# A change to a kernel

A Trainium2 kernel in raw Bass. Each change is traced through the code before it is run; then its result is given, and at the end why.

## The inputs

From the reference program:

~~~python
D_MODEL = 1024
BATCH = 1
SEQ = 1024
DEPTH = 1
DEC_BATCH = 8
DEC_SEQ = 1
PAST_LEN = 1024
PAGE_SIZE = 128
N_META = 16
D_RWKV = D_MODEL // 2
RWKV_HEAD = 64
H_RWKV = D_RWKV // RWKV_HEAD
LORA_DECAY = 64
LORA_A = 64
LORA_GATE = 128
D_FOX = D_MODEL // 2
FOX_HEAD = 64
H_FOX = D_FOX // FOX_HEAD
D_FF = 4 * D_MODEL
Q_BLOCK = 128
D_SHIFT = 3 * D_RWKV + LORA_DECAY + LORA_A + LORA_GATE
D_FOX_IN = 3 * D_FOX + H_FOX
D_GATES = 2 * D_MODEL
D_IN = D_SHIFT + D_FOX_IN + D_GATES
RMS_EPS = 1e-6
GN_EPS = 64e-5
kernel_name = 'rwkv7_fox_gated_hybrid_step'
~~~

The reference program's inputs, by name, type and shape:

~~~text
x_prompt: float32 [1, 1024, 1024]
x_sample: float32 [8, 1, 1024]
state_shift: float32 [1, 8, 1792]
state_wkv: float32 [1, 8, 8, 64, 64]
cache_k: float32 [1, 80, 128, 8, 64]
cache_v: float32 [1, 80, 128, 8, 64]
cache_logf: float32 [1, 80, 128, 8]
page_table: int32 [8, 8]
meta_tokens: float32 [16, 1024]
norm_mix: float32 [1, 1024]
w_in: float32 [1, 1024, 5384]
mu_shift: float32 [1, 1792]
w0: float32 [1, 512]
w_decay_up: float32 [1, 64, 512]
a0: float32 [1, 512]
w_a_up: float32 [1, 64, 512]
w_g_up: float32 [1, 128, 512]
k_k: float32 [1, 512]
k_a: float32 [1, 512]
r_k: float32 [1, 8, 64]
ln_x_w: float32 [1, 512]
ln_x_b: float32 [1, 512]
b_forget: float32 [1, 8]
w_br_rwkv: float32 [1, 512, 1024]
w_br_fox: float32 [1, 512, 1024]
w_out: float32 [1, 1024, 1024]
norm_ffn: float32 [1, 1024]
w_ffn_up: float32 [1, 1024, 4096]
w_ffn_down: float32 [1, 4096, 1024]
norm_final: float32 [1024]
~~~

## The kernel

This version passes the check below. Parts that the changes do not touch are left out, as marked.

~~~python
from contextlib import ExitStack
import numpy as np
import concourse.bass as bass
from concourse import mybir
from concourse.alu_op_type import AluOpType as ALU
F32 = mybir.dt.float32
F32R = mybir.dt.float32r
I32 = mybir.dt.int32
ACT = mybir.ActivationFunctionType
AX = mybir.AxisListType
P = 128
D = 1024
KT = D // P
# ... lines 14 to 16 left out
TT = 1050
NG, G = 3, TT // 3
# ... lines 19 to 26 left out
RW_T = 14
SCALE = HD ** -0.5
E_HALF = 0.6065306597126334
C_ID, C_ONE, C_BLK, C_SUF = 0, 128, 256, 384
# ... lines 31 to 35 left out
V_NM, V_NF, V_NL, V_MU, V_W0, V_A0, V_KK, V_KA, V_RK, V_LW, V_LB, V_EPS, V_GEPS, V_BF = (
    0, 8, 16, 24, 38, 42, 46, 50, 54, 58, 62, 66, 67, 68)
V_ALL = 70
PV_RW, PV_FOX, PV_GATE, PV_BR, PV_OUT, PV_FF = 7, 6, 8, 8, 4, 32
V_FOX0 = PV_RW
# ... lines 41 to 47 left out
SB_COLS = 56904
class Order:
    def __init__(self, eng, sem):
        self.eng, self.sem, self.base, self.n = eng, sem, 0, 0
# ... lines 52 to 63 left out
        self.sem, self.names, self.next = sem, names, 0
# ... lines 65 to 72 left out
def build(nc, A):
    with ExitStack() as ctx:
        def sem(name):
            return ctx.enter_context(nc.semaphore(name))
# ... lines 77 to 79 left out
        PS = ctx.enter_context(nc.psum_tensor("ps", [P, 8, 512], F32))
        chunk_dram = nc.dram_tensor("chunk_dram", [P, NC, 6, HP, C], F32, kind="Internal").ap()
        bg_dram = nc.dram_tensor("bg_dram", [P, 2 * HP, TT], F32, kind="Internal").ap()
        gate_dram = nc.dram_tensor("gate_dram", [2 * KT, P, TT], F32, kind="Internal").ap()
# ... lines 84 to 86 left out
        def own(name, at, *dims, dtype=F32):
            assert at + int(np.prod(dims)) <= SB_COLS
            return nc.alloc_sbuf_tensor_at(name, [P, *dims], dtype, offset=sb_at + 4 * at).ap()
        placed = 0
        def keep_tensor(name, *dims):
            nonlocal placed
            at, placed = placed, placed + -(-int(np.prod(dims)) // 8) * 8
            return own(name, at, *dims)
        cst = keep_tensor("constants", C_ALL)
        W = keep_tensor("weights", 2, D)
# ... lines 97 to 99 left out
        par = keep_tensor("params", V_ALL)
        lfT = keep_tensor("log_forget", TT)
        ht_at = placed
        HT = keep_tensor("normed", KT, TT)
        FX = keep_tensor("fox", 12, TT)
        ar = placed
        rw_end = ar + -(-RW_T * TT // 8) * 8
        arena = own("arena", ar, SB_COLS - ar)
        def view(at, *dims):
            n = int(np.prod(dims))
            assert ar <= at and at + n <= SB_COLS, (at, n)
            v = arena[:, at - ar:at - ar + n]
            if len(dims) == 2:
                v = v.rearrange("p (a b) -> p a b", a=dims[0])
            if len(dims) == 3:
                v = v.rearrange("p (a b c) -> p a b c", a=dims[0], b=dims[1])
            if len(dims) == 4:
                v = v.rearrange("p (a b c d) -> p a b c d", a=dims[0], b=dims[1], c=dims[2])
            return v
        class Region:
            def __init__(self, at, n):
                self.at, self.end = at, at + n
            def take(self, *dims):
# ... lines 123 to 125 left out
                v = view(self.at, *dims)
# ... lines 127 to 129 left out
        XT = view(ar, KT, TT)
        RW = view(ar, RW_T, TT)
        YT = view(SB_COLS - HP * TT, HP, TT)
        d_col = view(SB_COLS - HP * TT - 6 * HP * DEC, 6, HP, DEC)
        ar_end = SB_COLS - HP * TT - 6 * HP * DEC
        ident = cst[:, C_ID:C_ID + P]
        ones = cst[:, C_ONE:C_ONE + P]
        blk = cst[:, C_BLK:C_BLK + P]
        suf = cst[:, C_SUF:C_SUF + P]
        def grp(slot):
# ... lines 140 to 146 stand in the diff
        act_order, dve_order = sem("act_order"), sem("dve_order")
        out_stored, kv_stored, sh_stored = sem("out_stored"), sem("kv_stored"), sem("sh_stored")
        sp_stored = sem("sp_stored")
        sq_ready, sq_added = sem("sq_ready"), sem("sq_added")
        ssum_ready, rms_ready, h_ready = sem("ssum_ready"), sem("rms_ready"), sem("h_ready")
        sub_done, sub_read = sem("sub_done"), sem("sub_read")
        w_hi, w_split = [sem("w_hi0"), sem("w_hi1")], [sem("w_split0"), sem("w_split1")]
        h_hi, h_raw = sem("h_hi"), sem("h_raw")
# ... lines 155 to 161 stand in the diff
        WS = own("w_split", ar + 3 * KT * TT, 2, 2, D, dtype=F32R)
        def pe_unit(pe, v, s, x, nk=KT, late=True):
            pe.wait_ge(w_in[s], 16 * (v + 1))
            if not isinstance(v, int) or v > 0:
                pe.wait_ge(evac[s], v - PV_FILL if late else v)
            for k in range(nk):
                for g in range(NG):
                    last = pe.matmul(PS[:, 3 * s + g, 0:G], W[:, s, k * P:(k + 1) * P],
                                     x[:, k, g * G:(g + 1) * G], start=(k == 0), stop=(k == nk - 1))
            last.then_inc(unit_done, 1)
# ... lines 172 to 177 stand in the diff
        def pe_unit_split(pe, v, s, x, ready=None, of=FFN):
            ws, shift, filled = of
            pe.wait_ge(w_split[s], v + (shift + 1))
            if not isinstance(v, int) or v > 0:
                pe.wait_ge(evac[s], v - filled if filled else v)
            for k in range(KT):
                if ready is not None:
                    ready(k)
                for wh, xh in ((0, 0), (0, 1), (1, 0)):
                    for g in range(NG):
                        last = pe.matmul(PS[:, 3 * s + g, 0:G], ws[:, s, wh, k * P:(k + 1) * P],
                                         x[xh][:, k, g * G:(g + 1) * G], start=(k == 0 and wh + xh == 0),
                                         stop=(k == KT - 1 and wh == 1))
            last.then_inc(unit_done, 1)
        def act_split(act, v, s, of=FFN):
            act.wait_ge(w_in[s], 16 * (v + 1))
            if not isinstance(v, int) or v > 0:
                act.wait_ge(unit_done, 2 * v + s - 1)
            act.copy(of[0][:, s, 0], W[:, s]).then_inc(w_hi[s], 1)
# ... lines 197 to 202 stand in the diff
            for g in range(NG):
                last = pe.matmul(PS[:, g, 0:G], ones, sqsum[:, g * G:(g + 1) * G], start=True, stop=True)
            last.then_inc(ssum_ready, 1)
        def act_square(act, n, k, slot):
# ... lines 207 to 217 stand in the diff
            sq, sqsum, rstd = norms[n]
            dve.wait_ge(sq_ready, k + (KT * n + 1))
            if n or k:
# ... lines 221 to 231 stand in the diff
                self.left = [(s, g, k) for s in range(2) for g in range(NG) for k in range(KT)]
            def run(self, n=None):
                for s, g, k in self.left[:n]:
                    m = NG * s + g
                    if k == 0:
                        if g == 0:
                            self.pe.wait_ge(w_in[s], 16 * self.v + 16)
                        self.pe.wait_ge(sub_read, 2 * NG * self.v + (m + 1 - 2 * NG * V_FOX0))
                    last = self.pe.matmul(PS[:, 6 + m % 2, 0:G], W[:, s, k * P:(k + 1) * P],
                                          HT[:, k, g * G:(g + 1) * G], start=(k == 0), stop=(k == KT - 1))
                    if k == KT - 1:
                        last.then_inc(unit_done if g == NG - 1 else sub_done, 1)
                self.left = self.left[n:] if n is not None else []
        def act_fill(act, v, m, dst):
            s, g = divmod(m, NG)
            if g == NG - 1:
                act.wait_ge(unit_done, 2 * v + (s + 1))
            else:
                act.wait_ge(sub_done, 4 * v + (2 * s + g + 1 - 4 * V_FOX0))
            act.copy(dst, PS[:, 6 + m % 2, 0:G]).then_inc(sub_read, 1)
# ... lines 252 to 259 left out
        r_att = Region(ar, ar_end - ar)
# ... lines 261 to 269 left out
        vnat = view(ar_end - NC * 512, NC, 512)
        r_f = Region(ar_end - NC * 512 - 2 * TT, 2 * TT)
# ... lines 272 to 287 left out
        r_da = Region(r_att.at, ar_end - NC * 512 - r_att.at)
        slots = HT.rearrange("p a b -> p (a b)")
# ... lines 290 to 313 left out
        r_rw = Region(rw_end, ar_end - rw_end)
# ... lines 315 to 323 left out
        r_ch = Region(ar, ar_end - ar)
# ... lines 325 to 351 left out
        ch_dve = Steps(sem("ch_dve"), [f"scan_{p}" for p in range(HP)] + ["lm", "r", "k", "b", "a", "nat_b", "nat_v"]
                       + [f"mask_{m}{i}" for i in range(2) for m in "kb"] + ["xt_init"]
                       + [f"x_{lv}_{q}_{t}" for lv in LEVELS for q in range(2)
                          for t in (("x", "xt") if lv < N_LV - 1 else ("xt",))]
# ... lines 356 to 361 left out
        r_ds = Region(ar, ar_end - ar)
# ... lines 363 to 368 left out
        d_nat = view(r_ds.at, 6, P)
        dYn, dSQ = r_ds.take(512), r_ds.take(512)
        dst4 = r_ds.take(4, NH)
        assert r_ds.at <= ar_end - NC * 512 - 2 * TT
        BGb = view(ar_end - NC * 512 - 2 * HP * TT, 2 * HP, TT)
        assert r_da.at <= ar_end - NC * 512 - 2 * HP * TT
        sg_ready, sg_used, mg_ready = sem("sg_ready"), sem("sg_used"), sem("mg_ready")
        ff_raw, ff_hi, ff_ready, x_back = sem("ff_raw"), sem("ff_hi"), sem("ff_ready"), sem("x_back")
        MG = FX[:, HP:3 * HP, :]
        r_m = Region(ar + KT * TT, 5 * TT + 2 * TT)
# ... lines 379 to 381 left out
        RL = [norms[2][0][:, s] for s in range(2)]
        def sflat(bank, n, c0=0):
            return PS[0:C, bank:bank + 3 if bank == 0 else bank + 2, :].rearrange("p a b -> p (a b)")[:, c0:c0 + n]
        block = ctx.enter_context(nc.Block())
        @block.sync
        def _(sp):
            def load_w(v, s, wait=True):
                if wait:
                    sp.wait_ge(unit_done, 2 * v + s - 1)
                sp.dma_start(W[:, s, :], A["wu"][bass.ds(2 * v + s, 1), :, :].rearrange("o p n -> (o p) n")
                             if not isinstance(v, int) else A["wu"][2 * v + s]).then_inc(w_in[s], 16)
            def load_pairs(v0, v1):
# ... lines 394 to 410 stand in the diff
            sp.dma_start(A["o_sh"], sh_out).then_inc(sh_stored, 16)
            def keep_tile(kind, p, src):
                sp.dma_start(chunk_dram[:, :, kind, p, :], src[:, p, 0:TP].rearrange("p (c t) -> p c t", c=NC))\
                  .then_inc(prep_stored, 16)
            for p in range(HP):
                sp.wait_ge(pd, 3 * p + 3)
                for kind, src in enumerate((RW[:, 0:HP], RW[:, HP:2 * HP], RW[:, 2 * HP:3 * HP], LW, KK, BB)):
                    keep_tile(kind, p, src)
            sp.wait_ge(pa, 2 + 4 * HP)
            sp.dma_start(bg_dram, BG).then_inc(bg_stored, 16)
            def load_chunk(c):
                src = chunk_dram[:, c] if isinstance(c, int) else chunk_dram[:, bass.ds(c, 1)]\
                    .rearrange("p o a b t -> p (o a) b t")
                sp.dma_start(CH, src).then_inc(st_in, 16)
            def sp_chunk(c, gates, more):
# ... lines 426 to 429 left out
                for s in range(2):
                    if gates:
                        sp_gate(c - C_FOX, s)
                    load_w(c + (V_FOX0 + 1), s)
            def sp_gate(x, s):
                sp.wait_ge(sub_read, 2 * NG * x + (2 * NG * PV_FOX + NG * s + NG + 2))
                dst = gate_dram[2 * x + s] if isinstance(x, int) else gate_dram[bass.ds(2 * x + s, 1)]\
                    .rearrange("o p n -> (o p) n")
                sp.dma_start(dst, SGs[:, s]).then_inc(g_stored[s], 16)
# ... lines 439 to 450 left out
            sp.dma_start(A["o_sp"], St).then_inc(sp_stored, 16)
            sp.dma_start(dS.rearrange("p b h k -> p (b h k)"), A["st"]).then_inc(ds_load, 16)
# ... lines 453 to 457 left out
            def spread(dst, kind):
                for e in range(2):
                    sp.dma_start(dst[e * HD:(e + 1) * HD].rearrange("p b h k -> p (b h k)"),
                                 samp_dram[kind, e * (DEC // 2):(e + 1) * (DEC // 2), :]
                                 .rearrange("b n -> (b n)").partition_broadcast(HD)).then_inc(ds_load, 16)
            for dst, kind in ((dKK, 1), (dW, 0), (dB, 2), (dK, 3)):
                spread(dst, kind)
# ... lines 465 to 470 left out
            for s in range(2):
                sp_gate(x, s)
                load_w(x + (V_GATE0 + 1), s)
# ... lines 474 to 476 left out
            sp.dma_start(A["o_ss"], dS.rearrange("p b h k -> p (b h k)")).then_inc(out_stored, 16)
# ... lines 478 to 483 left out
            with sp.Fori(NC - C_FOX + 1, PV_GATE) as x:
                for s in range(2):
                    sp_gate(x, s)
                    load_w(x + (V_GATE0 + 1), s)
            sp.wait_ge(lf_ready, 1)
            sp.dma_start(cneg_dram, f_c[0:NH, :]).then_inc(cneg_stored, 16)
            sp.dma_start(A["o_lf"], lfT[0:NH, :]).then_inc(out_stored, 16)
            sp.dma_start(A["o_kv"], FX[:, HP:3 * HP, :]).then_inc(kv_stored, 16)
            sp.wait_ge(cneg_stored, 16)
            sp.wait_ge(ids_in, 16)
            def page_id(n, pg):
                return sp.value_load(PT_SB[0:1, bass.ds(n * NPG + pg, 1)], min_val=0, max_val=POOL - 1)
            def load_keys(n, s):
                for pg in range(NPG):
                    page = page_id(n, pg)
                    sp.dma_start(Kp[s][:, pg, :, :],
                                 A["kp"][bass.ds(page, 1), :, :, :].rearrange("o p h t -> (o p) h t"))\
                      .then_inc(kp_in[s], 16)
                    sp.dma_start(lfp[:, n, pg, :],
                                 A["vp"][bass.ds(page, 1), :, NH * HD:VW].rearrange("o p h -> (o p) h"))\
                      .then_inc(lfp_in, 16)
            def load_values(n, s):
                for pg in range(NPG):
                    page = page_id(n, pg)
                    sp.dma_start(Vp[s][:, pg, :],
                                 A["vp"][bass.ds(page, 1), :, :].rearrange("o p n -> (o p) n"))\
# ... lines 510 to 539 left out
            sp.dma_start(XT, A["xt"]).then_inc(x_back, 16)
            def gates_back(n):
                for s in range(2):
                    src = gate_dram[2 * n + s] if isinstance(n, int) else gate_dram[bass.ds(2 * n + s, 1)]\
# ... lines 544 to 546 left out
            with sp.Fori(1, KT) as n:
                sp.wait_ge(sg_ready, 2 * n)
                gates_back(n)
                load_w(n + V_BR0, 0)
                load_w(n + V_BR0, 1)
            load_pairs(V_OUT0, V_FF0 + 1)
            with sp.Fori(V_FF0 + 1, PAIRS) as v:
                for s in range(2):
                    sp.wait_ge(w_split[s], v + (PV_RW - V_FF0))
                    load_w(v, s, wait=False)
            for k in range(KT):
                sp.wait_ge(h_ready, 2 * KT + k + 1)
                sp.dma_start(A["o_y"][:, k, :], HT[:, k, :]).then_inc(out_stored, 16)
            sp.wait_ge(kv_stored, 16)
            sp.wait_ge(sp_stored, 16)
# ... lines 562 to 572 stand in the diff
            pe.wait_ge(evac[0], PV_RW)
            pe.wait_ge(evac[1], PV_RW)
            pe.wait_ge(pa, 2)
            for p in range(HP):
                for m in range(2):
                    if p:
                        pe.wait_ge(pa, 2 + 2 * p - 1 + m)
                    rows = slice(m * HD, (m + 1) * HD)
                    for g in range(NG):
                        last = pe.matmul(PS[:, 3 * m + g, 0:G], wl[rows, p * P:(p + 1) * P],
                                         RW[rows, 12, g * G:(g + 1) * G], start=True, stop=True)
                    last.then_inc(pp, 1)
            for p in range(HP):
                for m in range(2):
# ... lines 587 to 593 left out
                    for g in range(NG):
                        last = pe.matmul(PS[:, 3 * m + g, 0:G], blk, ptmp[m][:, g * G:(g + 1) * G],
                                         start=True, stop=True)
                    last.then_inc(pp, 1)
            for p in range(HP):
                if p == 0:
                    pe.wait_ge(pa, 2 + 3 * HP)
                else:
                    pe.wait_ge(pa, 2 + 3 * HP + p)
                for g in range(NG):
                    last = pe.matmul(PS[:, g, 0:G], wg[:, p * P:(p + 1) * P],
                                     RW[:, 13, g * G:(g + 1) * G], start=True, stop=True)
# ... lines 606 to 611 stand in the diff
                def wait(steps, name):
                    pe.wait_ge(steps.sem, steps.after(c, name))
                def natural(src, bank, name):
                    for p in range(HP):
                        last = pe.transpose(PS[0:C, bank, p * P:(p + 1) * P], src[:, p], ident)
                    ch_pe.done(last, name)
                def vcols(h):
                    at = h % HP * P + h // HP * HD
                    return slice(at, at + HD)
                def hrows(h):
                    return slice(h // HP * HD, (h // HP + 1) * HD)
# ... lines 623 to 732 left out
            for k in range(KT):
                for g in range(NG):
                    last = pe.matmul(PS[0:NH, g, 0:G], wf[:, k, :], HT[:, k, g * G:(g + 1) * G],
# ... lines 736 to 753 left out
            pe.wait_ge(sub_read, 2 + 2 * NG * PV_FILL)
# ... lines 755 to 758 left out
            def pe_keys(n, s):
                for pg in range(NPG):
                    for hp in range(HP):
                        at = DA_COL + pg * NH + 2 * hp
                        last = pe.matmul(PS[:, 7, at:at + 2], Kp[s][:, pg, hp, :],
                                         qbd[:, hp, bass.ds(n, 1), :].rearrange("p o h -> p (o h)"),
                                         start=True, stop=True)
                last.then_inc(kp_used, 1)
            def pe_values(n, s):
                for hp in range(HP):
                    for pg in range(NPG):
                        last = pe.matmul(PS[:, 7, DA_COL + 2 * hp:DA_COL + 2 * hp + 2], Vp[s][:, pg, hp * P:(hp + 1) * P],
                                         da_s[:, bass.ds(n, 1), pg, 2 * hp:2 * hp + 2]
# ... lines 772 to 836 left out
            for s in range(1, NPG):
                pe.matmul(bias4[:, :, 0:NPG - s, :], ones, lfp[:, :, s:NPG, :], start=False, stop=False)
            last = pe.matmul(bias4, ones[0:NH, :],
                             lfd[0:NH].unsqueeze(2).to_broadcast([NH, DEC, NPG, NH]), start=False, stop=True)
            last.then_inc(da_ready, 1)
            last = pe.matmul(PS[:, 5, 0:DEC * NH].rearrange("p (b a h) -> p a b h", b=DEC, a=HP), ones,
# ... lines 843 to 847 left out
            pe.matmul(PS[:, 4, 256:256 + DEC * NH], ones[0:DEC * NH, :], da_dg[0:DEC * NH], start=True,
                      stop=True).then_inc(da_ready, 1)
            pe.wait_ge(da_step, 5)
            pe.matmul(PS[:, 4, 384:384 + DEC * NH], ones, da_den, start=True, stop=True)\
              .then_inc(da_ready, 1)
            with pe.Fori(HP // 2, HP) as i:
                pe_pair(i, HP // 2, vp_in, pe_values)
            pe.wait_ge(da_step, 6)
            pe.wait_ge(o_done, 2)
            with pe.Fori(V_BR0, V_OUT0) as v:
                pe_unit(pe, v, 0, YT, HP)
                pe_unit(pe, v, 1, FX, HP)
            pe.wait_ge(mg_ready, KT)
            with pe.Fori(V_OUT0, V_OUT0 + PV_OUT) as v:
                pe_unit(pe, v, 0, MG)
# ... lines 863 to 869 stand in the diff
                pe_unit_split(pe, KT * c + j + V_FF0, 0, halves(HS))
                pe_unit_split(pe, KT * c + j + V_FF0, 1, halves(HS))
            def pe_down(c):
                v0 = KT * c + (V_FF0 + KT // 2)
                pe_unit_split(pe, v0, 0, halves(FS), lambda k: pe.wait_ge(ff_ready, KT * c + (k + 3)))
                pe_unit_split(pe, v0, 1, halves(FS))
                with pe.Fori(1, KT // 2) as j:
                    pe_unit_split(pe, j + v0, 0, halves(FS))
                    pe_unit_split(pe, j + v0, 1, halves(FS))
            with pe.Fori(1, KT // 2) as j:
                pe_up(0, j)
            pe_down(0)
            with pe.Fori(1, FF_CH) as c:
                with pe.Fori(0, KT // 2) as j:
                    pe_up(c, j)
                pe_down(c)
            pe.wait_ge(evac[0], PAIRS - PV_FILL)
            pe_norm(pe, 2)
# ... lines 888 to 914 stand in the diff
            for p in range(HP):
                for m, dst, par0 in ((0, LW, V_W0), (1, BB, V_A0)):
                    act.wait_ge(pp, 2 * p + m + 1)
                    act.activation(g3(dst[:, p]), grp(m), ACT.Sigmoid,
                                   bias=par[:, par0 + p:par0 + p + 1]).then_inc(pa, 1)
            for p in range(HP):
                act.wait_ge(pp, 2 * HP + 2 * p + 1)
                act.activation(g3(ptmp[0]), grp(0), ACT.Sqrt).then_inc(pa, 1)
            for p in range(HP):
                act.wait_ge(pp, 4 * HP + p + 1)
                act.copy(g3(GT[:, p]), grp(0)).then_inc(pa, 1)
            act.wait_ge(pd, 3 * HP)
            for kind, src in ((1, KK), (2, BB), (3, RW[:, HP:2 * HP]), (4, RW[:, 0:HP]), (5, RW[:, 2 * HP:3 * HP])):
                order(act.copy(d_col[:, kind], src[:, :, TP:TS]))
# ... lines 929 to 937 left out
            def gate_out(x, m):
                s, g = divmod(m, NG)
                if g == 0:
                    act.wait_ge(g_stored[s], 16 * x + 16)
                act_fill(act, x + V_GATE0, m, SGs[:, s, g * G:(g + 1) * G])
            def act_chunk(c, gates):
                def out(m):
                    if gates:
                        gate_out(c - C_FOX, m)
                    else:
                        s, g = divmod(m, NG)
                        act_fill(act, c + V_FOX0, m, FX[:, bass.ds(2 * c + s, 1), g * G:(g + 1) * G]
# ... lines 950 to 952 left out
                here = bass.ds(c * C, C)
# ... lines 954 to 956 left out
                ch_act.done(act.copy(Vc, CH[:, 2]), "v")
                wait(ch_dve, "scan_3")
                ch_act.done(act.activation(E1, Lc, ACT.Exp), "e1")
                ch_act.done(act.activation(E3, Lc, ACT.Exp, scale=-1.0), "e3")
# ... lines 961 to 965 left out
                ch_act.done(act.copy(Kn[0:C], PS[0:C, 0, :]), "nat_k")
                wait(ch_pe, "nat_a")
                ch_act.done(act.copy(An[0:C], PS[0:C, 2, :]), "nat_a")
                wait(ch_pe, "z")
                ch_act.done(act.copy(Zm[0:C], PS[0:C, 3, :]), "z")
                def quad(ap, q):
                    return ap[0:C, 4 * q:4 * q + 4].rearrange("p a b -> p (a b)")
                for q in range(2):
                    wait(ch_pe, f"x_{q}")
                    ch_act.done(act.copy(quad(Xm, q), PS[0:C, q, 0:4 * C]), f"x_{q}")
                out(2)
                for lv in LEVELS:
                    for q in range(2):
# ... lines 979 to 981 left out
                        ch_act.done(act.copy(quad(T1, q), PS[0:C, q, 0:4 * C]), f"t1_{lv}_{q}")
# ... lines 983 to 985 left out
                ch_act.done(act.copy(WT, PS[:, 0, 0:HP * C].rearrange("p (a b) -> p a b", a=HP)), "wt")
# ... lines 987 to 991 left out
                ch_act.done(act.activation(gst[0:C, 2], gst[0:C, 1], ACT.Ln, scale=1.0 / HD,
                                           bias=par[0:C, V_GEPS:V_GEPS + 1]), "ln")
                wait(ch_act, "ln")
                ch_act.done(act.activation(gst[0:C, 3], gst[0:C, 2], ACT.Exp, scale=-0.5), "rstd")
                out(5)
                wait(ch_pe, "yt")
                for p in range(HP):
                    ch_act.done(act.activation(YT[:, p, here], PS[:, 0, p * C:(p + 1) * C], ACT.Identity,
                                               scale=par[:, V_LW + p:V_LW + p + 1],
                                               bias=par[:, V_LB + p:V_LB + p + 1]), f"y_{p}")
# ... lines 1002 to 1007 left out
            act.copy(d_nat[0:HP * DEC].rearrange("p k c -> p (k c)"),
# ... lines 1009 to 1011 left out
            order(act.activation(g3(f_neg[0:NH]), PS[0:NH, 0:3, 0:G], ACT.Identity,
                                 bias=par[0:NH, V_BF:V_BF + 1]))
            order(act.activation(f_t[0:NH], f_neg[0:NH], ACT.Abs))
            order(act.activation(f_t[0:NH], f_t[0:NH], ACT.Exp, scale=-1.0))
            act.activation(f_t[0:NH], f_t[0:NH], ACT.Ln,
                           bias=cst[0:NH, C_ONE:C_ONE + 1]).then_inc(f_read, 1)
            for t in range(NC):
                act.wait_ge(vt_ready, t + 1)
                act.copy(vnat[0:C, t, :], PS[0:C, 3 + t % 2, :]).then_inc(vt_read, 1)
            with act.Fori(NC - C_FOX, PV_GATE) as x:
                for m in range(2 * NG):
                    gate_out(x, m)
            act.wait_ge(ds_var, 1)
            order(act.activation(dst4[0:DEC, 2], dst4[0:DEC, 1], ACT.Ln, scale=1.0 / HD,
                                 bias=par[0:DEC, V_GEPS:V_GEPS + 1]))
            act.activation(dst4[0:DEC, 3], dst4[0:DEC, 2], ACT.Exp, scale=-0.5).then_inc(ds_act, 1)
            act.wait_ge(ds_pe, 2)
            for p in range(HP):
                act.activation(YT[:, p, TP:TS], PS[:, 2, p * DEC:(p + 1) * DEC], ACT.Identity,
                               scale=par[:, V_LW + p:V_LW + p + 1],
                               bias=par[:, V_LB + p:V_LB + p + 1]).then_inc(ds_act, 1)
            def act_pair(i):
                def exps(j):
# ... lines 1035 to 1042 left out
                    act.activation(Pm[0:C, j % 2, 0:n], sflat(bank, n), ACT.Exp,
                                   bias=rowmax[0:C, j % 2:j % 2 + 1],
                                   accum_out=rowsum[0:C, j % 4:j % 4 + 1]).then_inc(p_ready, 1)
                def blocks(j):
                    hl, qt = tiles[j]
                    for g in range(groups[j]):
                        n = gr_before[j] + g
                        if n % 2 == 0:
# ... lines 1051 to 1055 left out
                            act.copy(PTm[0:C, j % 2, 4 * g:4 * g + m, :],
# ... lines 1057 to 1077 left out
            with act.Fori(0, PV_OUT) as j:
                for s in range(2):
                    act.wait_ge(evac[s], j + (V_OUT0 - PV_FILL + 1))
                    act_square(act, 1, 2 * j + s, s)
            act_split(act, V_FF0, 0)
            act_rms(act, 1)
            for k in range(KT):
                act.wait_ge(h_raw, k + 1)
                act.copy(HS[:, 0, k], norms[1][0][:, k % 2]).then_inc(h_hi, 1)
                if k == 2:
                    act_split(act, V_FF0, 1)
            def act_up(c):
                with act.Fori(0, KT // 2) as j:
                    for s in range(2):
                        act.wait_ge(unit_done, 2 * KT * c + 2 * j + (2 * V_FF0 + s + 1))
                        act.wait_ge(ff_ready, KT * c + 2 * j + (s + 1))
                        act.activation(g3(RL[s]), grp(s), ACT.Relu).then_inc(evac[s], 1)
                        act_split(act, KT * c + j + (V_FF0 + 1), s)
                        act.wait_ge(ff_raw, KT * c + 2 * j + (s + 1))
                        act.copy(FS[:, 0, bass.ds(2 * j + s, 1)].rearrange("p o n -> p (o n)"), RL[s])\
                           .then_inc(ff_hi, 1)
            with act.Fori(0, FF_CH - 1) as c:
                act_up(c)
                with act.Fori(0, KT // 2) as j:
                    for s in range(2):
                        act_split(act, KT * c + j + (V_FF0 + KT // 2 + 1), s)
            act_up(FF_CH - 1)
            for j in range(KT // 2):
                for s in range(2):
                    v = PAIRS - KT // 2 + j
                    act.wait_ge(evac[s], v + 1 - PV_FILL)
                    act_square(act, 2, 2 * j + s, s)
                    if v + 1 < PAIRS:
                        act_split(act, v + 1, s)
            act_rms(act, 2)
# ... lines 1113 to 1136 stand in the diff
            def mix_pair(i, more):
                for s in range(2):
# ... lines 1139 to 1147 stand in the diff
                    mix(dve.tensor_tensor(mtmp[:, TP:TS], sh_in[:, tile, :].rearrange("p o n -> p (o n)"),
                                          cut(TP, TS), ALU.subtract))
                    dve.scalar_tensor_tensor(cut(0, TT), mtmp, par[:, bass.ds(2 * i + (V_MU + s), 1)],
                                             cut(0, TT), ALU.mult, ALU.add).then_inc(mixed, 1)
                    dve.wait_ge(mixed, 2 * i + (s + 1))
# ... lines 1153 to 1160 stand in the diff
                    dve.wait_ge(pa, 10)
                order(dve.tensor_scalar(LW[:, p], LW[:, p], -E_HALF, None, ALU.mult))
                order(dve.tensor_scalar(KK[:, p], k_, par[:, V_KK + p:V_KK + p + 1], None, ALU.mult))
                dve.tensor_tensor(ptmp[0], KK[:, p], KK[:, p], ALU.mult).then_inc(pd, 1)
                order(dve.tensor_scalar(mtmp, BB[:, p], 1.0, par[:, V_KA + p:V_KA + p + 1],
                                        ALU.subtract, ALU.mult))
                order(dve.scalar_tensor_tensor(k_, mtmp, 1.0, k_, ALU.add, ALU.mult))
                dve.scalar_tensor_tensor(ptmp[1], r_, par[:, V_RK + p:V_RK + p + 1], k_, ALU.mult, ALU.mult)\
                   .then_inc(pd, 1)
                dve.wait_ge(pa, 11 + p)
                order(dve.tensor_scalar(ptmp[0], ptmp[0], 1e-12, None, ALU.max))
                order(dve.reciprocal(ptmp[0], ptmp[0]))
# ... lines 1173 to 1175 left out
                dve.tensor_tensor(g3(BON[:, p]), grp(1), g3(v_), ALU.mult).then_inc(pd, 1)
# ... lines 1177 to 1184 left out
            with dve.Fori(0, NC) as c:
# ... lines 1186 to 1192 left out
                for p in range(HP):
                    done(dve.tensor_tensor_scan(Lc[:, p], ones[:, 0:C], CH[:, 3, p], 0.0, ALU.mult, ALU.add),
                         f"scan_{p}")
                done(dve.tensor_tensor(Lm, Lc, CH[:, 3], ALU.subtract), "lm")
# ... lines 1197 to 1208 left out
                for i in range(2):
                    for m, dst, bank in (("k", MK, 4), ("b", MB, 0)):
                        wait(ch_pe, f"prod_{m}{i}")
                        done(dve.tensor_tensor(
                            dst[0:C].rearrange("p (e a) x t -> p e a (x t)", e=2)[:, :, 2 * i:2 * i + 2],
# ... lines 1214 to 1216 left out
                done(dve.tensor_tensor(XTr[0:C], ident[0:C, 0:C].unsqueeze(1).to_broadcast([C, NH, C]),
                                       Bm[0][0:C], ALU.subtract), "xt_init")
                def quad(ap, q):
                    return ap[0:C, 4 * q:4 * q + 4].rearrange("p a b -> p (a b)")
                for lv in LEVELS:
                    for q in range(2):
                        wait(ch_pe, f"t2_{lv}_{q}")
                        if lv < N_LV - 1:
                            done(dve.tensor_tensor(quad(Xm, q), quad(Xm, q), PS[0:C, 2 + q, 0:4 * C],
                                                   ALU.subtract), f"x_{lv}_{q}_x")
                        done(dve.tensor_tensor(quad(XTr, q), quad(XTr, q), PS[0:C, 4 + q, 0:4 * C],
                                               ALU.subtract), f"x_{lv}_{q}_xt")
# ... lines 1229 to 1244 left out
                done(dve.tensor_tensor(ych, y, spread4(0), ALU.subtract), "center")
# ... lines 1246 to 1252 left out
            order(dve.tensor_tensor(lfT[0:NH], lfT[0:NH], f_t[0:NH], ALU.subtract))
# ... lines 1254 to 1264 left out
            order(dve.tensor_tensor(dS, dS, dT, ALU.subtract))
# ... lines 1266 to 1278 left out
            order(dve.tensor_tensor(heads(dYn[0:DEC]), heads(dYn[0:DEC]), spread(dst4[0:DEC, 0]), ALU.subtract))
# ... lines 1280 to 1299 left out
            def move(dst, src):
                return dve.tensor_scalar(dst, src, 1.0, None, ALU.mult)
# ... lines 1302 to 1306 left out
            def dve_pair(i, first, pages_out):
# ... lines 1308 to 1327 left out
                def output(j):
                    hl, qt = tiles[j]
                    dve.wait_ge(pv_done, N_IT * i + j + 1)
                    if j + 0 in DA_AT:
                        pages_out(bass.ds(NDA * i + (DA_AT.index(j) - NDA * first), 1))
                    half = slice(hl * HD, (hl + 1) * HD)
                    move(FX[half, bass.ds(i, 1), qt * C:(qt + 1) * C].rearrange("p o n -> p (o n)"),
                         PS[half, 7, 0:C]).then_inc(o_read, 1)
                def diagonal(j):
# ... lines 1337 to 1339 left out
                    order(dve.reciprocal(rowinv[0:C, j % 2:j % 2 + 1], rowsum[0:C, j % 4:j % 4 + 1]))
# ... lines 1341 to 1344 left out
                for hl in range(2):
                    half = slice(hl * HD, (hl + 1) * HD)
                    order(dve.tensor_scalar(qa[0:HD, hl, :],
                                            FX[half, bass.ds(i, 1), 0:TP].rearrange("p o n -> p (o n)"),
                                            SCALE, None, ALU.mult))
                    ins = dve.tensor_copy(ka[0:HD, hl, :],
                                          FX[half, bass.ds(i + HP, 1), 0:TP].rearrange("p o n -> p (o n)"))
                    ins.then_inc(qk_staged, 1)
                maxes(0)
                dve.tensor_copy(vst[0:C], vnat[0:C, :, bass.ds(i * P, P)]).then_inc(v_staged, 1)
# ... lines 1355 to 1380 left out
            order(dve.tensor_tensor(da_po, da_own, da_mx, ALU.subtract))
            dve.tensor_tensor(da_s, da_s, da_mx.rearrange("p (b h) -> p b h", b=DEC).unsqueeze(2)
                              .to_broadcast([P, DEC, NPG, NH]), ALU.subtract).then_inc(da_step, 1)
# ... lines 1384 to 1388 left out
            order(dve.reciprocal(da_mx, da_mx))
# ... lines 1390 to 1403 left out
            with dve.Fori(0, KT) as n:
                for s in range(2):
                    dst = MG[:, bass.ds(n, 1), :].rearrange("p o n -> p (o n)") if s == 0 else gtmp
                    dve.wait_ge(sg_ready, 2 * n + (s + 1))
                    dve.wait_ge(unit_done, 2 * n + (2 * V_BR0 + s + 1))
                    dve.tensor_tensor(g3(dst), g3(SG[:, s]), grp(s), ALU.mult).then_inc(evac[s], 1)
                    dve.wait_ge(evac[s], n + (V_BR0 - PV_FILL + 1))
                    dve.sem_inc(sg_used, 1)
                dst = MG[:, bass.ds(n, 1), :].rearrange("p o n -> p (o n)")
                dve.tensor_tensor(dst, dst, gtmp, ALU.add).then_inc(mg_ready, 1)
                dve.wait_ge(mg_ready, n + 1)
            dve.wait_ge(x_back, 16)
            order(dve.memset(norms[1][1], 0.0))
            def residual(j, unit, s):
                dst = g3(XT[:, bass.ds(2 * j + s, 1), :].rearrange("p o n -> p (o n)"))
                dve.wait_ge(unit_done, unit)
                dve.tensor_tensor(dst, dst, grp(s), ALU.add).then_inc(evac[s], 1)
# ... lines 1421 to 1424 left out
            dve_split(dve, V_FF0, 0)
            dve_rms(dve, 1, order)
            dve.sem_inc(ff_ready, 2)
            raw = norms[1][0]
            def low_half(k):
                dve.wait_ge(h_hi, k + 1)
                dve.tensor_tensor(HS[:, 1, k], raw[:, k % 2], HS[:, 0, k], ALU.subtract).then_inc(h_ready, 1)
            for k in range(KT):
                if k >= 2:
                    dve.wait_ge(h_ready, KT + k - 1)
                normed(dve, 1, k, V_NF, raw[:, k % 2]).then_inc(h_raw, 1)
                if k:
                    low_half(k - 1)
                if k == 4:
                    dve_split(dve, V_FF0, 1)
            low_half(KT - 1)
            def dve_up(c):
                with dve.Fori(0, KT // 2) as j:
                    for s in range(2):
                        dve.wait_ge(evac[s], KT * c + j + (V_FF0 - PV_FILL + 1))
                        dve.tensor_tensor(RL[s], RL[s], RL[s], ALU.mult).then_inc(ff_raw, 1)
                        dve_split(dve, KT * c + j + (V_FF0 + 1), s)
                        dve.wait_ge(ff_hi, KT * c + 2 * j + (s + 1))
                        dst = bass.ds(2 * j + s, 1)
                        dve.tensor_tensor(FS[:, 1, dst].rearrange("p o n -> p (o n)"), RL[s],
                                          FS[:, 0, dst].rearrange("p o n -> p (o n)"),
                                          ALU.subtract).then_inc(ff_ready, 1)
# ... lines 1452 to 1454 left out
            with dve.Fori(0, FF_CH - 1) as c:
                dve_up(c)
                with dve.Fori(0, KT // 2) as j:
                    for s in range(2):
                        dve_down(c, j, s)
                        dve_split(dve, KT * c + j + (V_FF0 + KT // 2 + 1), s)
            dve_up(FF_CH - 1)
            order(dve.memset(norms[2][1], 0.0))
            for j in range(KT // 2):
                for s in range(2):
                    dve_down(FF_CH - 1, j, s)
                    dve_add_square(dve, 2, 2 * j + s, s)
                    if j + 1 < KT // 2:
                        dve_split(dve, V_FF0 + KT * FF_CH - KT // 2 + j + 1, s)
            dve_rms(dve, 2, order)
            for k in range(KT):
                normed(dve, 2, k, V_NL, HT[:, k, :]).then_inc(h_ready, 1)
# ... lines 1472 to 1506 left out
def lay_out(inp):
    import numpy as np
    f = np.float32
    x = np.concatenate([inp["meta_tokens"], inp["x_prompt"][0], inp["x_sample"][:, 0],
                        np.zeros((TT - TS, D), f)])
    xt = x.T.reshape(KT, P, TT).transpose(1, 0, 2)
# ... lines 1513 to 1516 left out
    gr, gf = _tiles(w_g[:, :D]), _tiles(w_g[:, D:])
    pad = np.zeros((KT, P, D - NH * HD), f)
    br = np.concatenate([_tiles(inp["w_br_rwkv"][0]), pad], 2)
    bf = np.concatenate([_tiles(inp["w_br_fox"][0]), pad], 2)
    gates = np.stack([gr, gf], 1).reshape(2 * KT, P, D)
    branches = np.stack([br, bf], 1).reshape(2 * KT, P, D)
    up = _tiles(inp["w_ffn_up"][0])
    ff = []
    for c in range(FF_CH):
        ff += [up[c * KT:(c + 1) * KT], _tiles(inp["w_ffn_down"][0][c * D:(c + 1) * D])]
# ... lines 1527 to 1531 left out
    par = np.concatenate([cols(inp["norm_mix"][0]), cols(inp["norm_ffn"][0]), cols(inp["norm_final"]),
# ... lines 1533 to 1540 left out
    return {"xt": xt, "wu": wu, "cst": _constants(), "par": par,
# ... lines 1542 to 1546 left out
def give_back(o):
    y = o["o_y"].transpose(2, 1, 0).reshape(TT, D)
# ... lines 1549 to 1551 left out
    sp = o["o_sp"].reshape(2, HD, HP, HD).transpose(2, 0, 3, 1).reshape(NH, HD, HD)
# ... lines 1553 to 1572 left out
~~~

## The check

Each version is built for the chip and then run in the instruction-level simulator with its race detector on. The run must end, and the outputs must be finite and agree with the reference within bounds. A version can fail by a data race, a semaphore race, a deadlock, NaN or inf, wrong values, a read of memory that it has not written, or a refusal by the build. The simulator fills memory that was never written with NaN and refuses most reads of bytes that still belong to an earlier tile.

## Change 1, to the kernel above

~~~diff
--- before.py
+++ after.py
@@ -140,7 +140,8 @@
             return PS[:, 3 * slot:3 * slot + 3, 0:G]
         def g3(ap):
             return ap.rearrange("p (g n) -> p g n", g=NG)
-        consts_in, x_in = sem("consts_in"), sem("x_in")
+        consts_in, par_in = sem("consts_in"), sem("par_in")
+        x_in = [sem(f"x_in{k}") for k in range(KT)]
         w_in = [sem("w_in0"), sem("w_in1")]
         unit_done = sem("unit_done")
         evac = [sem("evac0"), sem("evac1")]
@@ -155,7 +156,7 @@
         norms = []
         for n in range(2):
             norms.append((own(f"squares{n}", ar + KT * TT, 2, TT), view(ar + (KT + 2) * TT, TT),
-                          view(ar + (KT + 3) * TT, TT)))
+                          view(ar_end - TT if n == 0 else ar + (KT + 3) * TT, TT)))
         norms.append((own("squares2", ht_at + 2 * KT * TT, 2, TT), FX[:, 10, :], FX[:, 11, :]))
         HS = own("h_split", ht_at, 2, KT, TT, dtype=F32R)
         FS = own("ff_split", ar + KT * TT, 2, KT, TT, dtype=F32R)
@@ -172,6 +173,7 @@
         H0 = [own("h0_high", ht_at + KT * TT, KT, TT, dtype=F32R), own("h0_low", rw_end, KT, TT, dtype=F32R)]
         WS0 = own("w0_split", ht_at + 2 * KT * TT, 2, 2, D, dtype=F32R)
         h0_hi, h0_ready = sem("h0_hi"), sem("h0_ready")
+        H0_words = own("h0_high_words", ht_at + KT * TT, KT, TT)
         RWKV, FFN = (WS0, 0, 0), (WS, PV_RW - V_FF0, PV_FILL)
         def halves(x):
             return x[:, 0], x[:, 1]
@@ -197,6 +199,19 @@
         def dve_split(dve, v, s, of=FFN):
             dve.wait_ge(w_hi[s], v + (of[1] + 1))
             dve.tensor_tensor(of[0][:, s, 1], W[:, s], of[0][:, s, 0], ALU.subtract).then_inc(w_split[s], 1)
+        def pe_norm0(pe):
+            pe.wait_ge(sq_added, KT)
+            pe.wait_ge(consts_in, 64)
+            for g in range(NG):
+                if g == 2:
+                    pe.wait_ge(rms_ready, 1)
+                pe.matmul(PS[:, 6 + g % 2, 0:G], ones, norms[0][1][:, g * G:(g + 1) * G], start=True,
+                          stop=True).then_inc(ssum_ready, 1)
+        def act_rms0(act):
+            for g in range(NG):
+                act.wait_ge(ssum_ready, g + 1)
+                act.activation(norms[0][2][:, g * G:(g + 1) * G], PS[:, 6 + g % 2, 0:G], ACT.Sqrt, scale=1.0 / D,
+                               bias=par[:, V_EPS:V_EPS + 1]).then_inc(rms_ready, 1)
         def pe_norm(pe, n):
             sqsum = norms[n][1]
             pe.wait_ge(sq_added, KT * (n + 1))
@@ -207,11 +222,11 @@
             if n or k >= 2:
                 act.wait_ge(sq_added, k + (KT * n - 1))
             act.activation(norms[n][0][:, slot],
-                           XT[:, k, :] if isinstance(k, int) else
+                           (XT if n else HT)[:, k, :] if isinstance(k, int) else
                            XT[:, bass.ds(k, 1), :].rearrange("p o n -> p (o n)"), ACT.Square)\
                .then_inc(sq_ready, 1)
         def act_rms(act, n):
-            act.wait_ge(ssum_ready, n + 1)
+            act.wait_ge(ssum_ready, n + NG)
             act.activation(g3(norms[n][2]), grp(0), ACT.Sqrt, scale=1.0 / D,
                            bias=par[:, V_EPS:V_EPS + 1]).then_inc(rms_ready, 1)
         def dve_add_square(dve, n, k, slot):
@@ -221,11 +236,15 @@
                 dve.wait_ge(sq_added, k + KT * n)
             dve.tensor_tensor(sqsum, sqsum, sq[:, slot], ALU.add).then_inc(sq_added, 1)
         def dve_rms(dve, n, order):
-            dve.wait_ge(rms_ready, n + 1)
+            dve.wait_ge(rms_ready, n + NG)
             order(dve.reciprocal(norms[n][2], norms[n][2]))
         def normed(dve, n, k, gain, dst):
             return dve.scalar_tensor_tensor(dst, XT[:, k, :], par[:, gain + k:gain + k + 1], norms[n][2],
                                             ALU.mult, ALU.mult)
+        def normed0(dve, k):
+            h = HT[:, k, :] if isinstance(k, int) else HT[:, bass.ds(k, 1), :].rearrange("p o n -> p (o n)")
+            gain = par[:, V_NM + k:V_NM + k + 1] if isinstance(k, int) else par[:, bass.ds(k + V_NM, 1)]
+            dve.scalar_tensor_tensor(h, h, gain, norms[0][2], ALU.mult, ALU.mult).then_inc(h_ready, 1)
         class Filler:
             def __init__(self, pe, v):
                 self.pe, self.v = pe, v
@@ -394,17 +413,16 @@
                 with sp.Fori(v0, v1) as v:
                     load_w(v, 0)
                     load_w(v, 1)
-            for n in range(4):
-                sp.dma_start(XT[:, 2 * n:2 * n + 2, :], A["xt"][:, 2 * n:2 * n + 2, :]).then_inc(x_in, 16)
+            sp.dma_start(par, A["par"]).then_inc(par_in, 16)
+            for k in range(KT):
+                sp.dma_start(HT[:, k, :], A["xt"][:, k, :]).then_inc(x_in[k], 16)
+                if k in (0, 3):
+                    load_w(0, k // 3, wait=False)
             sp.dma_start(cst, A["cst"]).then_inc(consts_in, 16)
-            sp.dma_start(par, A["par"]).then_inc(consts_in, 16)
-            load_w(0, 0, wait=False)
-            load_w(0, 1, wait=False)
             sp.dma_start(wf, A["wf"]).then_inc(consts_in, 16)
             sp.dma_start(wl, A["wl"]).then_inc(consts_in, 16)
             sp.dma_start(wg, A["wg"]).then_inc(consts_in, 16)
             sp.dma_start(PT_SB[:, :], A["page_table"]).then_inc(ids_in, 16)
-            sp.wait_ge(h_ready, KT)
             sp.dma_start(sh_in, A["sh"]).then_inc(lora_in, 16)
             load_pairs(1, V_FOX0 + 1)
             sp.wait_ge(mixed, RW_T)
@@ -562,11 +580,11 @@
             sp.wait_ge(out_stored, 16 * (2 + KT))
         @block.tensor
         def _(pe):
-            pe.wait_ge(consts_in, 80)
-            pe_norm(pe, 0)
-            pe.wait_ge(rms_ready, 1)
+            def sum_at(k):
+                if k == 5:
+                    pe_norm0(pe)
             pe_unit_split(pe, 0, 0, H0, lambda k: pe.wait_ge(h0_ready, k + 1), of=RWKV)
-            pe_unit_split(pe, 0, 1, H0, of=RWKV)
+            pe_unit_split(pe, 0, 1, H0, sum_at, of=RWKV)
             with pe.Fori(1, PV_RW) as v:
                 pe_unit_split(pe, v, 0, H0, of=RWKV)
                 pe_unit_split(pe, v, 1, H0, of=RWKV)
@@ -606,6 +624,7 @@
                 last.then_inc(pp, 1)
             pe.wait_ge(pd, 3 * HP)
             pe.wait_ge(pa, 2 + 4 * HP)
+            pe.wait_ge(h_ready, KT)
             pe.sem_inc(ch_pe.sem, 1)
             def pe_chunk(c):
                 fill = Filler(pe, c + V_FOX0)
@@ -863,7 +882,7 @@
                 pe_unit(pe, v, 1, MG)
             pe.wait_ge(evac[0], V_FF0 - PV_FILL)
             pe_norm(pe, 1)
-            pe.wait_ge(rms_ready, 2)
+            pe.wait_ge(rms_ready, 1 + NG)
             pe_unit_split(pe, V_FF0, 0, halves(HS), lambda k: pe.wait_ge(h_ready, KT + 1 + k))
             pe_unit_split(pe, V_FF0, 1, halves(HS))
             def pe_up(c, j):
@@ -888,27 +907,18 @@
         @block.scalar
         def _(act):
             order = Order(act, act_order)
-            act.wait_ge(consts_in, 80)
-            act.wait_ge(x_in, 64)
+            act.wait_ge(par_in, 16)
             for k in range(KT):
+                act.wait_ge(x_in[k], 16)
+                act.activation(H0[0][:, k], HT[:, k, :], ACT.Identity,
+                               scale=par[:, V_NM + k:V_NM + k + 1]).then_inc(h0_hi, 1)
+                if k in (0, 3):
+                    act_split(act, 0, k // 3, of=RWKV)
                 act_square(act, 0, k, k % 2)
-            act_split(act, 0, 0, of=RWKV)
-            act_rms(act, 0)
-            for k in range(KT):
-                act.wait_ge(h_ready, k + 1)
-                act.copy(H0[0][:, k], HT[:, k, :]).then_inc(h0_hi, 1)
-                if k == 2:
-                    act_split(act, 0, 1, of=RWKV)
-            def keep(v, s, dst):
-                act.wait_ge(unit_done, 2 * v + s + 1)
-                act.copy(g3(dst), grp(s)).then_inc(evac[s], 1)
-            act.wait_ge(h_ready, KT)
+            act_rms0(act)
             with act.Fori(0, PV_RW - 1) as v:
                 for s in range(2):
-                    keep(v, s, RW[:, bass.ds(2 * v + s, 1), :].rearrange("p o n -> p (o n)"))
                     act_split(act, v + 1, s, of=RWKV)
-            for s in range(2):
-                keep(PV_RW - 1, s, RW[:, 2 * PV_RW - 2 + s, :])
             act.wait_ge(mixed, RW_T)
             act.activation(RW[0:HD, 12, :], RW[0:HD, 12, :], ACT.Tanh).then_inc(pa, 1)
             act.activation(RW[:, 13, :], RW[:, 13, :], ACT.Sigmoid).then_inc(pa, 1)
@@ -1113,24 +1123,18 @@
         @block.vector
         def _(dve):
             order = Order(dve, dve_order)
-            dve.wait_ge(consts_in, 80)
-            dve.wait_ge(x_in, 64)
+            dve.wait_ge(par_in, 16)
             order(dve.memset(norms[0][1], 0.0))
             for k in range(KT):
+                dve.wait_ge(x_in[k], 16)
+                dve.wait_ge(h0_hi, k + 1)
+                dve.scalar_tensor_tensor(H0[1][:, k], HT[:, k, :], par[:, V_NM + k:V_NM + k + 1], H0_words[:, k],
+                                         ALU.mult, ALU.subtract).then_inc(h0_ready, 1)
+                if k in (0, 3):
+                    dve_split(dve, 0, k // 3, of=RWKV)
                 dve_add_square(dve, 0, k, k % 2)
-            dve_rms(dve, 0, order)
-            def low_half0(k):
-                dve.wait_ge(h0_hi, k + 1)
-                dve.tensor_tensor(H0[1][:, k], HT[:, k, :], H0[0][:, k], ALU.subtract).then_inc(h0_ready, 1)
-            dve_split(dve, 0, 0, of=RWKV)
-            for k in range(KT):
-                normed(dve, 0, k, V_NM, HT[:, k, :]).then_inc(h_ready, 1)
-                if k:
-                    low_half0(k - 1)
-                if k == 4:
-                    dve_split(dve, 0, 1, of=RWKV)
-            low_half0(KT - 1)
-            dve.wait_ge(h_ready, KT)
+            dve.wait_ge(rms_ready, NG)
+            order(dve.reciprocal(norms[0][2], norms[0][2]))
             mix = Order(dve, mix_order)
             dve.wait_ge(lora_in, 16)
             mix(dve.memset(mtmp[:, TS:TT], 0.0))
@@ -1139,9 +1143,11 @@
                     tile = bass.ds(2 * i + s, 1)
                     def cut(a, b):
                         return RW[:, tile, a:b].rearrange("p o n -> p (o n)")
-                    dve.wait_ge(evac[s], i + 1)
+                    dve.wait_ge(unit_done, 2 * i + (s + 1))
+                    dve.tensor_tensor(g3(cut(0, TT)), grp(s), g3(norms[0][2]), ALU.mult).then_inc(evac[s], 1)
                     if more:
                         dve_split(dve, i + 1, s, of=RWKV)
+                    dve.wait_ge(evac[s], i + 1)
                     mix(dve.tensor_copy(sh_out[:, tile, :], RW[:, tile, TP - 1:TS]))
                     mix(dve.tensor_tensor(mtmp[:, 1:TP], cut(0, TP - 1), cut(1, TP), ALU.subtract))
                     mix(dve.tensor_scalar(mtmp[:, 0:1], cut(0, 1), -1.0, None, ALU.mult))
@@ -1153,8 +1159,12 @@
             with dve.Fori(0, PV_RW - 1) as i:
                 mix.enter(i, 8)
                 mix_pair(i, True)
+                normed0(dve, i)
                 mix.leave(PV_RW - 1)
             mix_pair(PV_RW - 1, False)
+            for k in range(PV_RW - 1, KT):
+                normed0(dve, k)
+            dve.wait_ge(h_ready, KT)
             for p in range(HP):
                 r_, k_, v_ = RW[:, p, :], RW[:, HP + p, :], RW[:, 2 * HP + p, :]
                 if p == 0:
~~~

### Trace

1. The diff, in order.
- `consts_in` loses par, which gets `par_in`; `x_in` becomes eight semaphores.
- `norms[0][2]` (rstd) moves to `ar_end - TT`.
- `H0_words` is an F32 name for the `h0_high` bytes.
- `pe_norm0`/`act_rms0` sum squares in PSUM banks 6 and 7, with three increments each of `ssum_ready` and `rms_ready`.
- `act_square` n=0 reads HT. Thresholds become `n + NG`. `normed0` scales HT in place.
- SP loads x into HT, reorders loads, and drops its `h_ready` wait before `sh_in`.
- PE runs the sum inside unit (0,1) and gains `wait_ge(h_ready, KT)` before the chunks.
- ACT makes H0 high from raw x and loses `keep`. DVE makes H0 low, evacuates with rstd, and calls `normed0` in the mix loop.

2. Algebra. H0 holds x·gain, and the unit output is then multiplied by rstd per column. The `ones` matmul gives every partition the same column sum, so rstd depends only on the token, and W·(x·gain)·rstd equals W·(x·gain·rstd). The low half is `HT*gain - H0_words`, where `H0_words` has the same offset and shape as `H0[0]`. ACT writes those bytes, and DVE waits `h0_hi >= k + 1`. Zero padding columns give Sqrt(eps), finite after reciprocal. The values hold.

3. Startup. For k=0, ACT waits `x_in[0]` 16, writes high, splits W[0] after `w_in[0]` 16, and squares. DVE waits `h0_hi` 1, writes low, waits `w_hi[0]` 1 and then `sq_ready` 1. ACT at k=2 waits `sq_added` 1, which DVE reaches after k=0. At k=3 both split slot 1, whose load was issued after HT tile 3. At k=7 ACT waits `sq_added` 6. Every wait looks at earlier work. No cycle.

4. Does PE hang in the sum? Unit (0,0) waits `h0_ready` 1 to 8. In unit (0,1) at k=5, PE waits `sq_added` 8 and `consts_in` 64. Neither increment depends on PE. The four remaining transfers on `consts_in` (cst, wf, wl, wg) total exactly 64, so the wait needs all of them. g=0 writes bank 6, g=1 bank 7, and g=2 waits `rms_ready` 1, ACT's read of bank 6, before rewriting it. ACT on bank 6 beside PE on bank 7 is two banks. The open accumulation of slot 1 is in banks 3 to 5. Per the Trainium skill's PSUM page, `first_mm` clears written bits only in its own bank, so that group survives. Closed.

5. Semaphore totals. Norm 0 leaves `ssum_ready` = 3 and `rms_ready` = 3. Norm 1: `act_rms` waits 4, `pe_norm` supplies the fourth; ACT makes `rms_ready` 4, matching PE's `1 + NG` and DVE's `n + NG`. Norm 2 gives 5. `sq_ready` and `sq_added` still gain 8. `h_ready` gains 6 in the loop (i = 0..5) plus k = 6, 7, making 8, so later thresholds starting at KT+1 agree.

6. Mix loop. For i=0, s=0, DVE waits `unit_done` 1, multiplies banks 0-2 by rstd into RW tile 0, and increments `evac[0]` to 1. `dve_split(1,0)` waits `w_hi[0]` 2. ACT's split for v+1=1 waits `w_in[0]` 32 and `unit_done` 1; SP's load waits `unit_done` 1. PE's unit (1,0) waits `w_split[0]` 2 and `evac[0]` 1. For i=3, s=1: `unit_done` 8, `evac[1]` 4, `w_hi[1]` 5, each supplied by unit (3,1) or the load behind it. The last trip, i=6, has no split and brings `evac` to 7 = PV_RW. The wait `evac[s] >= i + 1` follows the write before the tile is read; by the Trainium skill's VectorE page, DRAIN does not secure a same-engine read. The new product has one PSUM input and one SBUF input: legal. `mix` still makes 4 calls per s, 8 per trip.

7. Overlaps with RW. Squares are tiles 8 and 9, sqsum tile 10. DVE first writes tile 8 at i=4, after waiting `rms_ready` 3. That follows ACT's last read of PSUM, PE's reads of sqsum, and DVE's adds, each ordered through `sq_added` and `ssum_ready`. H0 low starts at `rw_end` = ar + 14704, beyond RW's 14700 words. No conflict.

8. HT in place. `normed0(0)` overwrites tile 0 in trip 0. Readers of raw HT were ACT high (`h0_hi`), ACT square (`sq_ready`) and DVE low, whose completion reaches DVE through `h0_ready` to PE to `unit_done`. PE units read H0, not HT. The first printed PE reader of HT is Filler, behind `h_ready >= KT`. XT is refilled under `x_back` before its next printed use. Closed.

9. Lost waits. ACT and DVE no longer wait for cst directly. Both receive it transitively: PE waits `consts_in` 64 before `ssum_ready`, ACT waits that, and DVE waits `rms_ready`. par is covered by `par_in` on both. `keep` took ACT's `unit_done` wait, but `mixed >= RW_T` now orders ACT's access to RW.

10. Is the rstd place free for its whole life? ar_end = 56904 - 4200 - 192 = 52512, so rstd is 51462 to 52511, below `d_col` and YT. It must stay clear of H0 low, mtmp, sh_in and sh_out. Their `r_rw` placement lines are left out. Summing the kept tensors gives ar 26816 and rw_end 41520, so H0 low ends at 49920 and is clear. Where mtmp, sh_in and sh_out fall within the remaining words cannot be told.

11. Tail reads. `normed0` for k = 6, 7 reads rstd after the last `mixed`, while ACT may already write LW or BB through pa, PE and pp. Would a head tensor cover the last 1050 words? From rw_end to ar_end is 10992 words; two 4200-word tensors fit, a third does not. Placed from the start, they end at 8400, before rstd at 9942. The printed lines show no overlap, though exact offsets are hidden.

12. `sh_in` now loads early. Its old wait protected nothing printed; mixing still waits `lora_in` 16. Its address is unprinted.

13. Balance: counts, bank use and aliases close. The riskiest new access is the read of rstd at `ar_end - TT` during mixing and in the last two `normed0`; the write is closed by `dve.wait_ge(rms_ready, NG)`, and what remains is the unprinted placement. The forecast is a pass.

Verdict before the run: it passes the check (chance of passing: 80 in 100).

### Result

The version read memory that it had not written, or went out of bounds.

~~~text
RuntimeError: Attempt to read data for sbuf tensor h0_high_words_68 (id: 27) accessed memory that's potentially conflicting with
  - h0_high_65 (line 89, 
~~~

## Trying a fix

The message reports a read through `h0_high_words` of memory that conflicts with `h0_high`. Line 89 belongs to the latter's allocation, likely in `own`; the rest is cut. `H0_words` and `H0[0]` both start at `ht_at + KT * TT` and hold KT by TT four-byte words. For k=0, ACT writes `H0[0][:, 0]` and raises `h0_hi`. DVE waits for 1, then reads `H0_words[:, 0]`, a tensor never written. Timing is ordered, but the bytes still belong to `h0_high`. The change's added F32 alias set this off. The repair must read the high half through the tensor ACT wrote. The old `low_half0` did so beside an F32 input, so no copy is needed. No other printed read uses this alias.

~~~diff
--- before.py
+++ after.py
@@ -174,5 +174,4 @@
         WS0 = own("w0_split", ht_at + 2 * KT * TT, 2, 2, D, dtype=F32R)
         h0_hi, h0_ready = sem("h0_hi"), sem("h0_ready")
-        H0_words = own("h0_high_words", ht_at + KT * TT, KT, TT)
         RWKV, FFN = (WS0, 0, 0), (WS, PV_RW - V_FF0, PV_FILL)
         def halves(x):
@@ -1129,5 +1128,5 @@
                 dve.wait_ge(x_in[k], 16)
                 dve.wait_ge(h0_hi, k + 1)
-                dve.scalar_tensor_tensor(H0[1][:, k], HT[:, k, :], par[:, V_NM + k:V_NM + k + 1], H0_words[:, k],
+                dve.scalar_tensor_tensor(H0[1][:, k], HT[:, k, :], par[:, V_NM + k:V_NM + k + 1], H0[0][:, k],
                                          ALU.mult, ALU.subtract).then_inc(h0_ready, 1)
                 if k in (0, 3):
~~~

Writer and reader now name the same tensor, with `h0_hi` still between them, so the ownership refusal goes. Offsets and semaphore counts stay as they were. The new risk is the mixed F32 and F32R inputs of `scalar_tensor_tensor`; the printed lines show that mix only for `tensor_tensor`. A hidden second fault could be the placement of rstd at `ar_end - TT` or the early `sh_in` load. A pass is likelier than not. Chance of passing: 73 in 100.

The patched version passed the check.

The run confirms that reading `H0[0][:, k]` directly clears the refusal, that this F32 and F32R mix is accepted, and that rstd's place and the early `sh_in` load pass; the patched version was not run on a chip. The patch only quiets the ownership check: address, width and wait are as before. It gives up nothing but the extra name, and the printed code shows no other place to mend.

## Why change 1 failed

The simulator credits written bytes to the tensor that wrote them, and an equal address under another name does not inherit them. The rule comes from the check's statement and the message. Before the change, `low_half0` read ACT's own tensor. By the code, a chip would read the same address after `h0_hi`, the semaphore ordering that the Trainium skill's overview says engines need; the failing version was not run on one.

The trace in hindsight. Step 2 went wrong. It said that "`H0_words` has the same offset and shape as `H0[0]`. ACT writes those bytes" and took equal addresses for a written operand. It never asked under which tensor the bytes were written.

The printed code showed it: the one write is `act.activation(H0[0][:, k], ...)`, and the one use of `H0_words` is DVE's read. The check's statement supplied the rule.

Step 13 repeated the error with "counts, bank use and aliases close" and named the rstd placement as the riskiest access. The semaphore totals (3, 4 and 5 for `rms_ready`), the address 51462 for rstd and the mix-loop waits recount correctly, and the patched version passes with them unchanged.

To carry over. When a change adds a second SBUF allocation over bytes that another name owns, find the write made under the new name before its first read. A semaphore and an equal address do not satisfy the ownership check, while a read through the writer's own tensor does here.
